# A change to a kernel

A Trainium2 kernel in raw Bass. Each change is traced through the code before it is run; then its result is given, and at the end why.

## The inputs

From the reference program:

~~~python
D_MODEL = 2048
BATCH = 1
SEQ = 256
DEPTH = 1
DEC_BATCH = 8
DEC_SEQ = 8
PAST_LEN = 2048
PAGE_SIZE = 128
ATT_HEADS = 8
HEAD_DIM = 128
D_ATT = ATT_HEADS * HEAD_DIM
D_CONV = D_MODEL - D_ATT
CONV_WIDTH = 3
DIL_PAIRS = ((128, 1), (512, 4), (2048, 16))
ATT_WINDOW = max(w for w, _ in DIL_PAIRS)
BAND_BLOCK = 128
ROPE_THETA = 10000.0
PEER_HEADS = 8
N_SUBKEYS = 128
N_EXPERTS = N_SUBKEYS * N_SUBKEYS
PEER_KEY_DIM = 256
PEER_TOPK = 16
PEER_TOKEN_BLOCK = 128
PLE_DIM = 256
DEEPNORM_ALPHA = (2.0 * DEPTH) ** 0.25
DEEPNORM_BETA = (8.0 * DEPTH) ** -0.25
LN_EPS = 1e-5
kernel_name = "hymba_dilated_conv_peer_decoder_step"
_drawn_inputs = setup_inputs
def setup_inputs(seed: int = 0) -> dict:
    key = jax.random.key(seed)
    ks = jax.random.split(key, 24)
    nrm = lambda k, shape, s: jax.random.normal(k, shape, jnp.float32) * s
    n_buf = min(ATT_WINDOW, PAST_LEN)
    d_in = 3 * D_ATT + 3 * D_CONV
    return {
        "x_prompt": nrm(ks[0], (BATCH, SEQ, D_MODEL), 1.0),
        "x_sample": nrm(ks[1], (DEC_BATCH, DEC_SEQ, D_MODEL), 1.0),
        "state_attn_k": nrm(ks[2], (DEPTH, DEC_BATCH, n_buf, ATT_HEADS, HEAD_DIM), 1.0),
        "state_attn_v": nrm(ks[3], (DEPTH, DEC_BATCH, n_buf, ATT_HEADS, HEAD_DIM), 1.0),
        "state_conv": nrm(ks[4], (DEPTH, DEC_BATCH, CONV_WIDTH - 1, D_CONV), 1.0),
        "p_prompt": nrm(ks[5], (DEPTH, BATCH, SEQ, PLE_DIM), 1.0),
        "p_sample": nrm(ks[6], (DEPTH, DEC_BATCH, DEC_SEQ, PLE_DIM), 1.0),
        "w_in": nrm(ks[7], (DEPTH, D_MODEL, d_in), D_MODEL ** -0.5),
        "w_conv": nrm(ks[8], (DEPTH, CONV_WIDTH, D_CONV), CONV_WIDTH ** -0.5),
        "w_out": nrm(ks[9], (DEPTH, D_MODEL, D_MODEL), D_MODEL ** -0.5 * DEEPNORM_BETA),
        "ln1_g": 1.0 + nrm(ks[10], (DEPTH, D_MODEL), 0.01),
        "ln1_b": nrm(ks[11], (DEPTH, D_MODEL), 0.01),
        "peer_wq": nrm(ks[12], (DEPTH, D_MODEL, PEER_HEADS * PEER_KEY_DIM), D_MODEL ** -0.5),
        "peer_subkeys": nrm(ks[13], (DEPTH, 2, N_SUBKEYS, PEER_KEY_DIM // 2), (PEER_KEY_DIM // 2) ** -0.5),
        "peer_u": nrm(ks[14], (DEPTH, N_EXPERTS, D_MODEL), D_MODEL ** -0.5),
        "peer_v": nrm(ks[15], (DEPTH, N_EXPERTS, D_MODEL), DEEPNORM_BETA),
        "ln2_g": 1.0 + nrm(ks[16], (DEPTH, D_MODEL), 0.01),
        "ln2_b": nrm(ks[17], (DEPTH, D_MODEL), 0.01),
        "ple_gate": nrm(ks[18], (DEPTH, D_MODEL, D_MODEL), D_MODEL ** -0.5),
        "ple_proj": nrm(ks[19], (DEPTH, PLE_DIM, D_MODEL), PLE_DIM ** -0.5),
    }
def setup_inputs(seed=0):
    import zlib
    import numpy as np
    out = dict(_drawn_inputs(seed))
    spreads = {}
    factors = {}
    for name, (base, spread) in spreads.items():
        noise = np.random.default_rng([zlib.crc32(name.encode()), seed]).standard_normal(out[name].shape)
        drawn = base * np.exp(spread * noise) if base else spread * noise
        out[name] = __import__('jax').numpy.asarray(drawn.astype(out[name].dtype))
    for name, factor in factors.items():
        out[name] = (out[name] * factor).astype(out[name].dtype)
    return out
~~~

## The kernel

This version passes the check below. Parts that the changes do not touch are left out, as marked.

~~~python
import concourse.bass as bass
from concourse import mybir
from contextlib import ExitStack
D = 2048
HEADS, DH = 8, 128
DA = HEADS * DH
DC = D - DA
TP, NB, NS = 256, 8, 8
TS = NB * NS
N = TS + TP
PAST = 2048
KT = D // 128
SCALE = float(DH) ** -0.5
ALPHA = 2.0 ** 0.25
EPS = 1e-5
TILES = [(0, TS), (TS, 128), (TS + 128, 128)]
PH, NK, TOPK = 8, 128, 16
NF = 2 * PH
# ... lines 19 to 27 left out
PARTS, OLD_P = 5, 3
KV_AT = (96, 112, 120, 48, 56, 64, 144)
KVS = len(KV_AT)
GAP = (1, 0, 1, 1, 0, 1, 1, 1)
SCOLS = GA * RA + TS + GB * RB
# ... lines 33 to 39 stand in the diff
VEC_ROWS = [(1, j) for j in range(PAIRS) if j not in PE_ROWS] + [(2, j) for j in range(PAIRS)]
R1, NPE = PAIRS - len(PE_ROWS), len(PE_ROWS)
# ... lines 42 to 47 stand in the diff
T_MID = [(t, g, g + (4 if t else 0)) for t in range(3) for g in range(4)]
OUT_BANKS = ((0, 1, 4, 5), (2, 3, 6, 7))
T_LAST = [(t, g, OUT_BANKS[t // 2][g]) for t in range(3) for g in range(4)]
BUILD_BANKS = (2, 3, 6, 7)
SCORES = [(t, g, 4 * (g % 2) + t - 1) for g in range(4) for t in (1, 2)] + [(0, g, g) for g in range(2)]
T_ROUNDS = [(T_ALL, 8), (T_MID, 4), (T_LAST, 4)]
def decoder_step(nc, x_p, x_s, st_k, st_v, k_parts, v_parts, st_c, p_p, p_s, w_in, w_conv, w_out, ln1_g, ln1_b,
# ... lines 55 to 64 left out
    KB = 1024
# ... lines 66 to 83 left out
    def at(name, shape, dt, off):
        used.append(name)
        return nc.alloc_sbuf_tensor_at(name, shape, dt, offset=BASE + off)
    raw = at("w_raw", [128, 2, KP, CW], f32, 0)
    whi = at("w_hi", [128, 2, KP, CW], f32r, 16 * KB)
# ... lines 89 to 94 stand in the diff
    ubuf = at("conv_u", [128, 8, ZW], f32, 72 * KB)
    zbuf = at("conv_z", [128, 8, ZW], f32, 72 * KB + 8 * ZW * 4)
    crow = at("conv_state_rows", [2 * NB, DC], f32, 72 * KB)
    kv = [at(f"cache_part{i}", [128, 2 * DA], f32, a * KB) for i, a in enumerate(KV_AT)]
    ln1 = at("ln1_gain_bias", [128, 2, D], f32, 48 * KB)
    qpt = at("peer_queries", [128, NF, N], f32, 64 * KB)
    gm = at("gate_matrix", [128, 2 * 128, NK], f32, 0)
    plew = at("ple_weights", [128, 2, D], f32, 0)
    ples = at("ple_out_early", [128, 3, D], f32, 16 * KB)
# ... lines 104 to 119 left out
    xt = at("x_tokens", [128, 3, D], f32, 128 * KB)
# ... lines 121 to 131 left out
    ring = [at(f"expert_rows{i}", [128, D], f32, (152 if i < DSLOT else 96 - 24) * KB + i * 8 * KB) for i in range(NSLOT)]
    xd2 = at("decode_out_tokens", [128, D], f32, 152 * KB)
    xt2 = at("prompt_out_tokens", [128, 2, D], f32, 0)
# ... lines 135 to 140 stand in the diff
    esta = at("one_hot_second", [128, 2, EG, NK], f32, 180 * KB)
    emov_l = at("one_hot_first_late", [128, 2, EG, NK], f32, 184 * KB)
    esta_l = at("one_hot_second_late", [128, 2, EG, NK], f32, 188 * KB)
# ... lines 144 to 148 left out
    top = at("top_values", [128, NF, TOPK], f32, S0)
    topi = at("top_keys", [128, NF, TOPK], u32, S0 + 1 * KB)
    topf = at("top_keys_f", [128, NF, TOPK], f32, S0 + 2 * KB)
    ctop = at("cand_top", [128, PH, TOPK], f32, S0 + 3 * KB)
    cidx = at("cand_index", [128, PH, TOPK], u32, S0 + 3 * KB + 512)
# ... lines 154 to 160 stand in the diff
    esel_p = at("prompt_expert_part", [128, 2, 2, PH, TOPK], f32, 93 * KB)
    C0 = 48 * KB
    cand_c = at("chunk_candidates", [128, 2, TOPK, TOPK], f32, C0)
    hot_c = at("chunk_one_hot", [128, 2, TOPK, TOPK], f32, C0 + 2 * KB)
    top_c = at("chunk_top_values", [128, 4, TOPK], f32, C0 + 4 * KB)
    topi_c = at("chunk_top_keys", [128, 4, TOPK], u32, C0 + 4 * KB + 256)
    topf_c = at("chunk_top_keys_f", [128, 4, TOPK], f32, C0 + 4 * KB + 512)
    cidx_c = at("chunk_cand_index", [128, 2, TOPK], u32, C0 + 4 * KB + 768)
    cint_c = at("chunk_cand_rank_int", [128, 2, 2, TOPK], u32, C0 + 5 * KB)
# ... lines 170 to 177 stand in the diff
    off = [M0]
    def small(name, shape, dt, size):
        n = size
        for s in shape[1:]:
            n *= s
        t = at(name, shape, dt, off[0])
        off[0] += (n + 31) // 32 * 32
        return t
    ident = small("identity", [128, 128], f32, 4)
    subT = small("subkeys_T", [128, 2, NK], f32, 4)
    iota = small("iota", [128, NK], f32, 4)
    mx = small("row_max", [128, 4], f32, 4)
# ... lines 190 to 205 left out
    mc_add = small("new_mask_add", [128, NB, TS], bf16, 2)
    mc_mul = small("new_mask_mul", [128, NB, TS], bf16, 2)
    qpad = small("q_padded", [128, HEADS, 32], f32, 4)
    osb = small("decode_out", [128, 2 * DH], f32, 4)
    assert BASE + off[0] <= 229344, off[0]
    off[0] = shared
    idx_p = small("experts", [128, 2, PAIRS], u32, 4)
    idx_d = small("experts_decode", [128, 64], u32, 4)
# ... lines 214 to 220 stand in the diff
    subn = at("subkeys_rows", [128, 2, 128], f32, 76 * KB + 512)
    ctx = ExitStack()
    with ctx:
        PS = ctx.enter_context(nc.psum_tensor("psum", [128, 8, 512], f32))
        sem = lambda name: ctx.enter_context(nc.semaphore(name))
# ... lines 226 to 230 left out
        tp_done, th_ready, tl_ready = sem("transposed"), sem("t_hi_ready"), sem("t_lo_ready")
        dec_T = sem("decode_T_spread")
        small_T, small_ok = sem("small_transposed"), sem("small_copied")
        dstep = sem("dve_step")
# ... lines 235 to 247 left out
        att_ok, att_hi, att_lo, conv_lo = sem("attention_done"), sem("attention_hi"), sem("attention_lo"), sem("conv_lo_ready")
        var_ok, std_ok = sem("ln_var_ready"), sem("ln_std_ready")
# ... lines 250 to 255 stand in the diff
        d_in = [sem(f"decode_row_slot{i}_in") for i in range(DSLOT)]
        p_in = [sem(f"transposed_row_slot{i}_in") for i in range(2)]
        pt_ps, pt_ok, pd_mm, pd_rd = (sem("row_block_T_psum"), sem("row_block_T_copied"), sem("row_products"),
                                      sem("row_dots_read"))
        idx_ok, u_free, d_free = sem("experts_known"), sem("prompt_row_done"), sem("decode_row_done")
# ... lines 261 to 270 stand in the diff
        vl_d, vd_used = sem("v_lo_dve"), sem("v_piece_used")
        y_rd = sem("prompt_sums_read")
        y_zero = sem("decode_sums_zeroed")
        dots, gelu_ok = sem("dots_ready"), sem("gelu_ready")
        pack_rd, pack_in = sem("pack_ready"), sem("packed_in")
# ... lines 276 to 282 left out
        def T_part(use, t, g, low):
            k4, (c0, r) = slice(4 * g, 4 * g + 4), TILES[t]
            if t == 0 and use != 1:
                return (dec2 if use == 2 else dec)[:, k4, TS * low:TS * (low + 1)]
            if use == 2:
                return (thi2, tlo2)[low][:, k4, c0 - TS:c0 - TS + r]
            return (thi, tlo)[low][:, k4, c0:c0 + r]
# ... lines 290 to 322 stand in the diff
        GELU_AT = 114
# ... lines 324 to 327 left out
        def _(sp):
            copied = [0]
            def copies(count):
                n = (PAST - NS) * DA // 128
                for _ in range(count):
                    i = copied[0]
                    copied[0] += 1
                    src, dst = ((kst, oks), (vst, ovs))[i // 8 % 2]
# ... lines 336 to 347 left out
            sp.dma_start(ident[:, :], c_ident).then_inc(xd_in, 16)
            sp.dma_start(xt[0:TS, 0, :], xs_v).then_inc(xd_in, 16)
            load_piece(w_in, 0, 0, 0)
            sp.dma_start(xt[:, 1:3, :], xp_v).then_inc(x_in, 16)
# ... lines 352 to 354 left out
            for dst, src in ((cosb, c_cos), (sinb, c_sin), (mp_add, c_mp_add), (mp_mul, c_mp_mul),
                             (ms_add, c_ms_add), (ms_mul, c_ms_mul), (mc_add, c_mc_add),
                             (mc_mul, c_mc_mul), (iota, c_iota)):
                sp.dma_start(dst[...], src).then_inc(c2_in, 16)
# ... lines 359 to 363 left out
            def load_part(n):
# ... lines 365 to 367 left out
                src = k_parts[b * PARTS + i] if i < PARTS else v_parts[b * PARTS + i - PARTS]
                sp.dma_start(kv[n % KVS][:, :], src).then_inc(kv_in[n % KVS], 16)
# ... lines 370 to 417 left out
            sp.dma_start(xt[:, 1:3, :], xp_v).then_inc(x_in, 16)
            sp.dma_start(xt[0:TS, 0, :], xs_v).then_inc(x_in, 16)
# ... lines 420 to 428 left out
            for c in range(4):
# ... lines 430 to 435 stand in the diff
            sp.dma_start(pnat[:, 1:3, :], pp_v).then_inc(ple_in, 16)
# ... lines 437 to 441 left out
            for m in range(PIECES):
# ... lines 443 to 446 left out
                if m == 3:
                    sp.wait_ge(ab_mm, GROUPS)
# ... lines 449 to 458 left out
            sp.wait_ge(al_ok, NK)
# ... lines 460 to 523 left out
        def _(act):
# ... lines 525 to 534 left out
            def transposed_hi(use, first=0, last=12):
                for n in range(first, last):
                    t, g, bank = T_ROUNDS[use][0][n]
# ... lines 538 to 602 left out
            for i in range(2):
                A(dec[:, 4 * i:4 * i + 4, 0:TS], att[:, 4 * i:4 * i + 4, 0:TS], ACT.Copy)
                A(thi[:, 4 * i:4 * i + 4, TS:N], att[:, 4 * i:4 * i + 4, TS:N], ACT.Copy).then_inc(att_hi, 1)
            next_hi()
            act.wait_ge(conv_m, 1)
            A(thi[:, 8:16, TS:N], ubuf[:, :, 0:TP], ACT.Copy).then_inc(conv_hi, 1)
            for b in range(NB):
                A(dec[:, 8:16, b * NS:(b + 1) * NS], ubuf[:, :, Z0 + 10 * b:Z0 + 10 * b + NS], ACT.Copy).then_inc(conv_hi, 1)
# ... lines 611 to 621 left out
            def score_copy(n):
                act.wait_ge(sc_psum, n + 1)
                t, g, bank = SCORES[n]
# ... lines 625 to 627 left out
                A(dst.rearrange("p a c -> p (a c)"), PS[:, bank, :], ACT.Copy).then_inc(sc_ok, 1)
# ... lines 629 to 645 left out
            def gate_exp(n, t):
# ... lines 647 to 678 stand in the diff
                    m.then_inc(act_step, 1)
                    links[0] += 1
                    act.wait_ge(act_step, links[0])
                    v = emov[:, g % 2, :, :].rearrange("p a c -> p (a c)")
                    A(v, v, ACT.Relu, bias=1.0, scale=-1.0).then_inc(act_step, 1)
# ... lines 684 to 690 stand in the diff
                A(gm[:, EG * g:EG * g + EG, :].rearrange("p a c -> p (a c)"), PS[:, build_bank(g), :], ACT.Copy).then_inc(ev_a, 1)
            def ple_T_copy(t):
                c0, r = TILES[t]
                act.wait_ge(pT_psum, t + 1)
                A(pT[:, :, c0:c0 + r], PS[:, 6 + t % 2, 0:256].rearrange("p (a c) -> p a c", a=2)[:, :, 0:r], ACT.Copy).then_inc(pT_ok, 1)
            def ple_copy(n):
                c, t = divmod(n, 3)
                r = TILES[t][1]
# ... lines 699 to 705 stand in the diff
                    if q == 0 and i > 0:
                        act.wait_ge(pd_mm, i)
                    dst = (tokT if i < 0 else rowT)[:, 4 * q:4 * q + 4, :]
                    A(dst.rearrange("p a c -> p (a c)"), PS[:, 4 + q % 2, :], ACT.Copy).then_inc(pt_ok, 1)
# ... lines 710 to 714 left out
            for i in range(NPE):
# ... lines 716 to 720 left out
                if i == 8:
# ... lines 722 to 758 stand in the diff
                    A(ghs[:, k % ST, :], gm[:, :, k], ACT.Copy).then_inc(ah_ok, 1)
# ... lines 760 to 762 left out
                if m == 0:
                    act.wait_ge(u_free, len(VEC_ROWS))
                A(vhi[m % HS][:, :], vrl[m % RL][:, :], ACT.Copy).then_inc(vh_ok, 1)
# ... lines 766 to 773 left out
            def sigmoids(c, bank):
# ... lines 775 to 777 left out
                A(gsig[0:TS, 0, :], PS[0:TS, bank, :], ACT.Copy).then_inc(gsum_a, 1)
# ... lines 779 to 788 left out
        def _(dve):
            V = nc.vector
            step = [0]
            def link(ins, base=None):
                step[0] += 1
                ins.then_inc(dstep, 1)
                dve.wait_ge(dstep, step[0] if base is None else base + step[0])
            def transposed_lo(use, first=0, last=12):
                for n in range(first, last):
                    t, g, bank = T_ROUNDS[use][0][n]
                    c0, r = TILES[t]
# ... lines 800 to 803 left out
            def prompt_out(h):
                dve.wait_ge(s_pv, h + 1)
                V.tensor_scalar(att[:, h, TS:N], PS[:, 4 + h % 2, 0:TP], 1.0, None, ALU.mult).then_inc(s_po, 1)
# ... lines 807 to 816 left out
            def rope(t):
                r = TILES[t][1]
                hd = 2 * HEADS
                src = (qkv_s[:, 0:2 * DA] if t == 0 else qkv_p[:, t - 1, 0:2 * DA]).rearrange("p (h d) -> p h d", h=hd)
# ... lines 821 to 1058 left out
            def top_candidates(sel, r, h1):
                h0 = 0
                _, top, topi, topf, ctop, cidx, _, _, _, cand, _ = sel
# ... lines 1062 to 1077 left out
            def top_ranks(sel, r, h1):
                h0 = 0
                _, _, _, _, ctop, cidx, cint, cflt, _, cand, _ = sel
# ... lines 1081 to 1090 left out
            def top_select(sel, r, h1, q):
                h0 = 0
                _, _, _, topf, _, _, _, cflt, esel, _, hot = sel
                full = [r, h1 - h0, TOPK, TOPK]
                fv = topf[0:r, 2 * h0:2 * h1, :].rearrange("p (h q) k -> p h q k", q=2)
                hv = hot[0:r, h0:h1, :, :]
                link(V.tensor_tensor(hv, cflt[0:r, q, h0:h1, :].unsqueeze(3).broadcast_to(full),
                                     iota[0:r, 0:TOPK].unsqueeze(1).unsqueeze(1).broadcast_to(full), ALU.is_equal))
                link(V.tensor_tensor(hv, hv, fv[:, :, q, :].unsqueeze(2).broadcast_to(full), ALU.mult))
                link(V.tensor_reduce(esel[0:r, q, h0:h1, :], hv, AX, ALU.add))
            def experts(n, t):
                hn = PH // 2 if t == 0 else PH
                tops, parts = head_values(t)
                g = gates[:, t, 0:hn * TOPK].rearrange("p (h k) -> p h k", h=hn)
                V.tensor_tensor(g, tops[:, 0:hn, :], tops[:, 0:hn, 0:1].broadcast_to([128, hn, TOPK]),
                                ALU.subtract).then_inc(g_sub, 1)
                e1, e2 = (parts[:, q, 0:hn, :].rearrange("p h k -> p (h k)") for q in range(2))
                if t != 1:
                    o = idx_d[:, :] if t == 0 else idx_p[:, t - 1, :]
                    link(V.scalar_tensor_tensor(out=o, in0=e1, scalar=float(NK), in1=e2, op0=ALU.mult, op1=ALU.add))
                if t == 2:
                    V.memset(mx[:, 0:1], 0.0).then_inc(idx_ok, 1)
                if t > 0:
                    V.memset(mx[:, 1:2], 0.0).then_inc(e_ok, 1)
            def gate_sums(n, t):
                hn = PH // 2 if t == 0 else PH
                g = gates[:, t, 0:hn * TOPK].rearrange("p (h k) -> p h k", h=hn)
                dve.wait_ge(g_exp, n + 1)
                sums = ctop if t == 0 else esum
                link(V.tensor_reduce(sums[:, 0:hn, 0], g, AX, ALU.add))
                link(V.reciprocal(sums[:, 0:hn, 1], sums[:, 0:hn, 0]))
                link(V.tensor_tensor(g, g, sums[:, 0:hn, 1:2].broadcast_to([128, hn, TOPK]), ALU.mult))
            def select(t, c):
                dve.wait_ge(sc_ok, 2 * c + t)
# ... lines 1125 to 1131 left out
                if t == 1:
                    V.memset(mx[:, 2:3], 0.0).then_inc(ch_ok, 1)
                    e1, e2 = (esel_p[:, 0, q, 2 * c:2 * c + 2, :].rearrange("p h k -> p (h k)") for q in range(2))
                    V.scalar_tensor_tensor(out=idx_p[:, 0, 2 * TOPK * c:2 * TOPK * (c + 1)], in0=e1, scalar=float(NK), in1=e2,
                                           op0=ALU.mult, op1=ALU.add).then_inc(idx_ok, 1)
# ... lines 1137 to 1141 left out
            select(2, 2)
            def prompt_dot(t, j):
# ... lines 1144 to 1150 stand in the diff
                dve.wait_ge(pd_mm, i + 1)
                if i > 0:
# ... lines 1153 to 1184 stand in the diff
                    if t == 1 and j % 6 == 0 and 1 <= j // 6 <= NPE:
# ... lines 1186 to 1208 stand in the diff
                if i < 64:
                    if i == 0:
                        dve.wait_ge(pack_in, 16)
                    V.scalar_tensor_tensor(out=g, in0=g, scalar=1.0, in1=ydec, op0=ALU.mult, op1=ALU.mult,
# ... lines 1213 to 1219 stand in the diff
                    dve.wait_ge(d_free, i)
                    V.scalar_tensor_tensor(out=ydec, in0=g, scalar=hdot[:, 0, i - 64:i - 63], in1=ydec,
                                           op0=ALU.mult, op1=ALU.add).then_inc(d_free, 1)
                if i == 63:
                    dve.wait_ge(d_free, 64)
                    V.memset(mx[:, 3:4], 0.0).then_inc(dots, 1)
            def moments(t, parts):
# ... lines 1227 to 1234 left out
            def centre(n, t, parts):
# ... lines 1236 to 1244 left out
                if t == 1:
                    V.memset(mx[:, 0:1], 0.0).then_inc(y_rd, 1)
            def finish(t):
                r = TILES[t][1]
                x = out_tile(t)
                V.scalar_tensor_tensor(out=x, in0=x, scalar=std[0:r, 1:2], in1=ln2[0:r, 1, :],
                                       op0=ALU.mult, op1=ALU.add).then_inc(ln_ok, 1)
            def decode_sums():
# ... lines 1253 to 1255 left out
                V.memset(mx[:, 2:3], 0.0).then_inc(xd_ok, 1)
# ... lines 1257 to 1262 left out
            for m in range(PIECES):
                k = m // 2
                if m % 2 == 0:
                    dve.wait_ge(ah_ok, k + 1)
                    V.tensor_tensor(gls[:, k % ST, :], gm[:, :, k], ghs[:, k % ST, :].bitcast(f32), ALU.subtract).then_inc(al_ok, 1)
# ... lines 1268 to 1302 left out
        def _(pe):
            MM, TR = nc.tensor.matmul, nc.tensor.transpose
            def transposes(use, first=0, last=12):
                plan, again = T_ROUNDS[use]
                for n in range(first, last):
                    t, g, bank = plan[n]
# ... lines 1309 to 1311 left out
                    for j in range(4):
                        src = out_tile(t) if use == 2 else xt[0:r, t, :]
# ... lines 1314 to 1510 left out
            pe.wait_ge(tl_ready, 24)
# ... lines 1512 to 1517 stand in the diff
                        m = MM(PS[64 * half:64 * half + r, bank, j * 128:(j + 1) * 128], qpt[:, f, c0:c0 + r],
                               subT[:, f % 2, :], start=True, stop=True)
                m.then_inc(sc_psum, 1)
            for c in range(4):
                pe.wait_ge(acc_free, 15 + c)
                if c >= 2:
                    pe.wait_ge(sc_ok, 2 * c - 2)
# ... lines 1525 to 1533 left out
            pe.wait_ge(sc_ok, 10)
            def part_transposes(n):
# ... lines 1536 to 1567 stand in the diff
                    m = MM(PS[:, build_bank(g), j * NK:(j + 1) * NK], seconds(g)[:, j, :], firsts(g)[:, j, :], start=True, stop=True)
                m.then_inc(ab_mm, 1)
            def row_block_T(i, q):
                if q >= 2:
                    pe.wait_ge(pt_ok, 4 * i + q + 3)
                if i < 0:
                    src = xt[:, 1, :]
                else:
                    src = prow[i % 2][:, :]
# ... lines 1577 to 1602 left out
            for n in range(12):
                c, t = divmod(n, 3)
                c0, r = TILES[t]
# ... lines 1606 to 1627 left out
            weight_transposes(0)
            pe.wait_ge(eT_ok, 2)
            pe.wait_ge(x_sc, 1)
            add_tokens(1, range(4)).then_inc(x_acc, 1)
            pe.wait_ge(aT_ok, 1)
            for g in range(GROUPS // 2):
                build(g)
# ... lines 1635 to 1651 stand in the diff
                    pe.wait_ge(al_ok, k + 1)
                pe.wait_ge(vl_d, m + 1)
                for t in range(2):
                    tc = slice(t * 128, (t + 1) * 128)
                    for c in range(2):
                        cc = slice(c * CW, (c + 1) * CW)
                        i = split_mm(PS[:, 4 * h + 2 * t + c, :], (ghs[:, k % ST, tc], gls[:, k % ST, tc]),
                                     (vhi[m % HS][:, cc], vlo[m % RL][:, cc]), False, k == NK - 1)
# ... lines 1660 to 1678 left out
def _rope_tables():
    import numpy as np
    half = DH // 2
# ... lines 1682 to 1756 left out
~~~

## The check

Each version is built for the chip and then run in the instruction-level simulator with its race detector on. The run must end, and the outputs must be finite and agree with the reference within bounds. A version can fail by a data race, a semaphore race, a deadlock, NaN or inf, wrong values, a read of memory that it has not written, or a refusal by the build. The simulator fills memory that was never written with NaN and refuses most reads of bytes that still belong to an earlier tile. The race detector takes semaphore waits and drains, with what follows from them, as order. Queue order serves between TensorE's matmuls and transposes, except in the row-tile case below; on another engine it does not order a compute instruction's write after an earlier compute instruction's read, whatever the distance. It also counts as data races, when nothing orders them, two engines on one PSUM bank and 32-partition quadrant, reads included; two matmuls from different row tiles of one tiling mode into one bank and quadrant; and two Pool instructions in which different Q7 cores both read or both write the same 16 partitions, the cores being counted from each operand's start partition. A wait on an engine's compute instruction covers its earlier compute instructions. Most reads of SBUF or PSUM bytes last written under another tensor's name are refused, padding included.

## Change 1, to the kernel above

~~~diff
--- before.py
+++ after.py
@@ -33,7 +33,7 @@
 ZW = 2 + TP + NB * (2 + NS)
 Z0 = 2 + TP
 IN_CHUNKS = (0, 1, 2, 3, 4, 5, 6, 7, 10, 11, 8, 9)
-NSLOT = 7
+NSLOT = 6
 DSLOT = 3
 PAIRS = PH * TOPK
 PE_ROWS = tuple(7 * i + 1 for i in range(18))
@@ -42,6 +42,7 @@
 HALF = D // 2
 EG = 4
 GROUPS = 2 * 128 // EG
+OPEN = GROUPS * 3 // 4
 PIECES = 2 * NK
 RL, HS, ST = 5, 3, 3
 T_ALL = [(t, g, (4 * t + g) % 8) for t in range(3) for g in range(4)]
@@ -89,6 +90,7 @@
     wlo = at("w_lo", [128, 2, KP, CW], f32r, 32 * KB)
     zrows = at("conv_rows_out", [2 + 2 * NB, DC], f32, 72 * KB + 8 * ZW * 4)
     sc0 = at("decode_peer_scores", [128, NF // 2, NK], f32, 40 * KB)
+    sc0b = at("decode_peer_scores_kept", [128, NF // 2, NK], f32, 76 * KB)
     cand0 = at("decode_candidates", [128, PH, TOPK, TOPK], f32, 64 * KB)
     hot0 = at("decode_one_hot", [128, PH, TOPK, TOPK], f32, 72 * KB)
     qkv_p = at("qkv_prompt", [128, 2, 3 * DA], f32, 48 * KB)
@@ -135,6 +137,7 @@
     prow = [at(f"transposed_expert_rows{i}", [128, D], f32, a * KB) for i, a in enumerate((72, 184))]
     rowT = at("expert_rows_T", [128, KT, 128], f32, 176 * KB)
     tokT = at("prompt_tokens_T", [128, KT, 128], f32, 64 * KB)
+    xb = at("second_half_tokens", [128, D], f32, 120 * KB)
     diag = at("dot_diagonal", [128, 128], f32, 80 * KB)
     esum = at("gate_sums", [128, PH, 2], f32, 54 * KB)
     emov = at("one_hot_first_gated", [128, 2, EG, NK], f32, 176 * KB)
@@ -154,7 +157,7 @@
     cint = at("cand_rank_int", [128, 2, PH, TOPK], u32, S0 + 4 * KB)
     cflt = at("cand_rank", [128, 2, PH, TOPK], f32, S0 + 5 * KB)
     esel = at("expert_part", [128, 2, PH, TOPK], f32, S0 + 6 * KB)
-    DECODE_SEL = (sc0[:, :, :], top, topi, topf, ctop, cidx, cint, cflt, esel, cand0, hot0)
+    DECODE_SEL = (sc0b[:, :, :], top, topi, topf, ctop, cidx, cint, cflt, esel, cand0, hot0)
     psc1 = at("first_peer_scores", [128, 2, 4, NK], f32, 56 * KB)
     psc2 = at("second_peer_scores", [128, 4, 4, NK], f32, 84 * KB)
     ctop_p = at("prompt_cand_top", [128, 2, PH, TOPK], f32, 92 * KB)
@@ -170,8 +173,12 @@
     cflt_c = at("chunk_cand_rank", [128, 2, 2, TOPK], f32, C0 + 5 * KB + 256)
     def chunk_sel(t, c):
         hs = slice(2 * c, 2 * c + 2)
-        return (psc1[:, c % 2, :, :] if t == 1 else psc2[:, c, :, :], top_c, topi_c, topf_c, ctop_p[:, t - 1, hs, :], cidx_c, cint_c, cflt_c,
-                esel_p[:, t - 1, :, hs, :], cand_c, hot_c)
+        if t == 1:
+            return (psc1[:, c % 2, :, :], top_c, topi_c, topf_c, ctop_p[:, 0, hs, :], cidx_c, cint_c, cflt_c,
+                    esel_p[:, 0, :, hs, :], cand_c, hot_c)
+        tops = ctop_p[:, 1, :, :].rearrange("p (a c) k -> p a c k", a=2)[:, :, c, :]
+        parts = esel_p[:, 1, :, :, :].rearrange("p q (a c) k -> p q a c k", a=2)[:, :, :, c, :]
+        return (psc2[:, c, :, :], top_c, topi_c, topf_c, tops, cidx_c, cint_c, cflt_c, parts, cand_c, hot_c)
     def head_values(t):
         return (ctop, esel) if t == 0 else (ctop_p[:, t - 1, :, :], esel_p[:, t - 1, :, :, :])
     M0 = 192 * KB
@@ -214,7 +221,7 @@
     gates = small("gates", [128, 3, 128], f32, 4)
     hdot = small("dots", [128, 3, 128], f32, 4)
     eT = small("expert_parts_T", [128, 2, 2, 128], f32, 4)
-    aT = small("expert_weights_T", [128, 128], f32, 4)
+    aT = small("expert_weights_T", [128, 2, 128], f32, 4)
     ghs = small("gate_matrix_hi", [128, ST, 2 * 128], f32r, 4)
     gls = small("gate_matrix_lo", [128, ST, 2 * 128], f32r, 4)
     assert BASE + off[0] <= 229344, off[0]
@@ -250,6 +257,7 @@
         ln_ok = sem("ln_done")
         ln1_in, ln2_in = sem("ln1_in"), sem("ln2_in")
         sc_psum, sc_ok = sem("scores_psum"), sem("scores_copied")
+        sc_kept = sem("decode_scores_kept")
         ch_ok = sem("chunk_selected")
         g_sub, g_exp = sem("gate_logits"), sem("gate_exp")
         u_in = [sem(f"row_slot{i}_in") for i in range(NSLOT)]
@@ -261,10 +269,11 @@
         e_ok, eT_ps, eT_ok = sem("expert_parts_ready"), sem("expert_parts_T"), sem("expert_parts_T_copied")
         a_ok, aT_ps, aT_ok = sem("weights_ready"), sem("weights_T"), sem("weights_T_copied")
         em_ok, es_a, es_d = sem("one_hot_first_ready"), sem("one_hot_second_act"), sem("one_hot_second_dve")
-        es_e, em_a = sem("one_hot_second_early"), sem("one_hot_first_act")
-        ab_mm, ev_a, ev_d = sem("gate_matrix_psum"), sem("gate_matrix_act"), sem("gate_matrix_dve")
+        em_a = sem("one_hot_first_act")
+        ab_mm, ev_a = sem("gate_matrix_psum"), sem("gate_matrix_act")
         act_step = sem("act_step")
         x_sc, x_acc = sem("x_scaled"), sem("x_in_sums")
+        xb_in, xa_in = sem("second_half_twice"), sem("first_half_twice")
         ple_out, ple_back = sem("ple_written"), sem("ple_read_back")
         v_raw = [sem(f"v_slot{i}_in") for i in range(RL)]
         ah_ok, al_ok, vh_ok = sem("gate_hi_ready"), sem("gate_lo_ready"), sem("v_hi_ready")
@@ -290,33 +299,22 @@
         slot_of = lambda n: (n + DSLOT) % NSLOT
         W_MAIN, W_GATE = (raw, whi, wlo), (graw, ghi, glo)
         ydec = xt[:, 0, :]
-        early = lambda g: GROUPS // 2 <= g < GROUPS * 3 // 4
-        by_dve = lambda g: g >= GROUPS * 3 // 4 and g % 4 == 3
-        deep = lambda g: g >= GROUPS // 2
+        deep = lambda g: g >= OPEN
+        first_act = lambda g: not deep(g)
+        second_act = lambda g: g < OPEN + 4 or g % 2 == 0
         def firsts(g):
             return (emov_l if deep(g) and g % 4 > 1 else emov)[:, g % 2, :, :]
         def seconds(g):
-            if early(g):
-                return gm[:, EG * g:EG * g + EG, :]
             return (esta_l if deep(g) and g % 4 > 1 else esta)[:, g % 2, :, :]
         def hots_free(g):
-            if g >= GROUPS // 2 + 4:
-                return g - 3
-            return GROUPS // 2 if deep(g) else g - 1
+            return g - 3 if g >= OPEN + 4 else OPEN if g >= OPEN + 2 else g - 1
         out_tile = lambda t: xd2[0:TS, :] if t == 0 else xt2[:, t - 1, :]
         def build_bank(g):
-            return BUILD_BANKS[g % 4] if g < GROUPS // 2 else BUILD_BANKS[g % 2]
-        def hots_act(g):
-            return sum(not by_dve(x) and not early(x) for x in range(g + 1))
-        def builds_act(g):
-            return sum(not by_dve(x) for x in range(g + 1))
-        def builds_dve(g):
-            return sum(by_dve(x) for x in range(g + 1))
-        first_act = lambda g: g < GROUPS // 2
-        def firsts_act(g):
-            return sum(first_act(x) for x in range(g + 1))
-        def firsts_dve(g):
-            return sum(not first_act(x) for x in range(g + 1))
+            return BUILD_BANKS[g % 2 if deep(g) else g % 4]
+        def seconds_act(g):
+            return sum(second_act(x) for x in range(g + 1))
+        def seconds_dve(g):
+            return sum(not second_act(x) for x in range(g + 1))
         U_AT = {(7 * i) // 4: i for i in range(64)}
         W_AT = {118 + (15 * i) // 8: 64 + i for i in range(64)}
         DECODE_AT = {**U_AT, **W_AT}
@@ -430,6 +428,11 @@
                 load_chunk(wq, c, 64 + c * PPC, 2 if c == 0 else 0, (2, 1, 2, 1))
             sp.wait_ge(ln_ok, 3)
             sp.dma_start(xt[TS:128, 0, :], xt[0:TS, 0, :]).then_inc(pack_in, 16)
+            for h in range(2):
+                sp.dma_start(xb[64 * h:64 * h + 64, :], xt[64:128, 2, :]).then_inc(xb_in, 16)
+            sp.wait_ge(tp_done, 24)
+            sp.wait_ge(xb_in, 32)
+            sp.dma_start(xt[64:128, 2, :], xt[0:64, 2, :]).then_inc(xa_in, 16)
             sp.wait_ge(w_lo_ready, 80)
             sp.dma_start(plew[:, :, :], wple_v).then_inc(ple_in, 16)
             sp.wait_ge(w_used, 80)
@@ -647,32 +650,35 @@
                 w = PAIRS // 2 if t == 0 else PAIRS
                 act.wait_ge(g_sub, n + 1)
                 A(gates[:, t, 0:w], gates[:, t, 0:w], ACT.Exp).then_inc(g_exp, 1)
-            def dots_gelu(n, t, w):
+            def dots_gelu(n, t, c0, w):
                 act.wait_ge(dots, n + 1)
-                A(hdot[:, t, 0:w], hdot[:, t, 0:w], ACT.Gelu).then_inc(gelu_ok, 1)
+                A(hdot[:, t, c0:c0 + w], hdot[:, t, c0:c0 + w], ACT.Gelu).then_inc(gelu_ok, 1)
             def parts_copy(n):
                 act.wait_ge(eT_ps, n + 1)
                 A(eT[:, n, :, :].rearrange("p a c -> p (a c)"), PS[:, n, 0:256], ACT.Copy).then_inc(eT_ok, 1)
             def weights_copy(n):
                 act.wait_ge(aT_ps, n + 1)
-                A(aT[:, :], PS[:, 2 + n, 0:128], ACT.Copy).then_inc(aT_ok, 1)
+                if n == 0:
+                    A(aT[:, 0, :], PS[:, 2, 0:128], ACT.Copy).then_inc(aT_ok, 1)
+                else:
+                    A(aT[:, 1, 64 * (n - 1):64 * n], PS[:, (3, 6)[n - 1], 0:64], ACT.Copy).then_inc(aT_ok, 1)
             links = [0]
             def one_hots(g):
                 n, c0 = g // (GROUPS // 2), EG * (g % (GROUPS // 2))
-                if early(g):
-                    act.wait_ge(pack_rd, 1)
-                elif g >= 2:
+                if g >= 2:
                     act.wait_ge(ab_mm, hots_free(g))
                 else:
                     act.wait_ge(u_free, R1)
                     act.wait_ge(pd_mm, NPE)
+                if g == OPEN + 2:
+                    act.wait_ge(pack_rd, 1)
                 for j in range(EG):
                     m = A(seconds(g)[:, j, :], iota[:, :], ACT.Abs, bias=eT[:, n, 1, c0 + j:c0 + j + 1], scale=-1.0)
                 m.then_inc(act_step, 1)
                 links[0] += 1
                 act.wait_ge(act_step, links[0])
                 v = seconds(g).rearrange("p a c -> p (a c)")
-                A(v, v, ACT.Relu, bias=1.0, scale=-1.0).then_inc(es_e if early(g) else es_a, 1)
+                A(v, v, ACT.Relu, bias=1.0, scale=-1.0).then_inc(es_a, 1)
                 if first_act(g):
                     for j in range(EG):
                         m = A(emov[:, g % 2, j, :], iota[:, :], ACT.Abs, bias=eT[:, n, 0, c0 + j:c0 + j + 1], scale=-1.0)
@@ -684,7 +690,7 @@
                     links[0] += 1
                     act.wait_ge(act_step, links[0])
                     for j in range(EG):
-                        m = A(emov[:, g % 2, j, :], emov[:, g % 2, j, :], ACT.Copy, scale=aT[:, c0 + j:c0 + j + 1])
+                        m = A(emov[:, g % 2, j, :], emov[:, g % 2, j, :], ACT.Copy, scale=aT[:, n, c0 + j:c0 + j + 1])
                     m.then_inc(em_a, 1)
             def build_copy(g):
                 act.wait_ge(ab_mm, g + 1)
@@ -699,7 +705,12 @@
                 act.wait_ge(ple_ps, n + 1)
                 A(ples[0:r, t, c * CW:(c + 1) * CW], PS[0:r, 6 + n % 2, :], ACT.Copy).then_inc(ple_ok, 1)
             def scale_tokens(t):
-                A(xt[:, t, :], xt[:, t, :], ACT.Copy, scale=ALPHA).then_inc(x_sc, 1)
+                if t == 1:
+                    A(xt[:, 1, :], xt[:, 1, :], ACT.Copy, scale=ALPHA).then_inc(x_sc, 1)
+                    return
+                act.wait_ge(xb_in, 32)
+                A(xt[0:64, 2, :], xt[0:64, 2, :], ACT.Copy, scale=ALPHA)
+                A(xt[64:128, 2, :], xb[64:128, :], ACT.Copy, scale=ALPHA).then_inc(x_sc, 1)
             def row_T_copies(i):
                 for q in range(4):
                     act.wait_ge(pt_ps, 4 * i + q + 5)
@@ -722,37 +733,43 @@
                     gate_exp(1, 2)
                 if i == 11:
                     parts_copy(1)
-            dots_gelu(0, 1, 128)
+            dots_gelu(0, 1, 0, 128)
             act.wait_ge(eT_ok, 2)
             weights_copy(0)
             scale_tokens(1)
             act.wait_ge(aT_ok, 1)
             act.wait_ge(ple_out, 32)
             one_hots(0)
+            A(sc0b[:, :, :], sc0[:, :, :], ACT.Copy).then_inc(sc_kept, 1)
             for g in range(GROUPS // 2):
                 if g + 1 < GROUPS // 2:
                     one_hots(g + 1)
                 build_copy(g)
-                if g == 12:
+                if g == GROUPS // 2 - 4:
                     gate_exp(2, 0)
-                if g >= GROUPS // 4 * 3 // 2:
-                    for x in range(2):
-                        one_hots(GROUPS // 2 + 2 * (g - GROUPS // 4 * 3 // 2) + x)
-            dots_gelu(1, 2, 128)
+                    dots_gelu(1, 2, 0, 64)
+            scale_tokens(2)
             weights_copy(1)
-            scale_tokens(2)
-            for g in range(GROUPS // 2, GROUPS):
-                if g + 3 < GROUPS and not by_dve(g + 3) and not early(g + 3):
-                    one_hots(g + 3)
-                if not by_dve(g):
-                    build_copy(g)
-            act.wait_ge(ev_a, builds_act(GROUPS - 1))
-            act.wait_ge(ev_d, builds_dve(GROUPS - 1))
+            act.wait_ge(aT_ok, 2)
+            one_hots(GROUPS // 2)
+            for g in range(GROUPS // 2, OPEN):
+                if g + 1 < OPEN:
+                    one_hots(g + 1)
+                build_copy(g)
+            for g in range(OPEN, OPEN + 4):
+                one_hots(g)
+            dots_gelu(2, 2, 64, 64)
+            weights_copy(2)
+            for g in range(OPEN, GROUPS):
+                build_copy(g)
+                if g + 4 < GROUPS and second_act(g + 4):
+                    one_hots(g + 4)
+            act.wait_ge(ev_a, GROUPS)
             act.wait_ge(pack_rd, 1)
             for m in range(PIECES):
                 k = m // 2
                 if m == GELU_AT:
-                    dots_gelu(2, 0, 64)
+                    dots_gelu(3, 0, 0, 64)
                 if m % 2 == 0:
                     if k >= ST:
                         act.wait_ge(vd_used, 2 * (k - ST) + 2)
@@ -1144,7 +1161,10 @@
                 n = VEC_ROWS.index((t, j))
                 g = ring[slot_of(n)][:, :]
                 dve.wait_ge(u_in[slot_of(n)], 16 * (n // NSLOT + 1))
-                V.scalar_tensor_tensor(out=g, in0=g, scalar=1.0, in1=xt[:, t, :], op0=ALU.mult, op1=ALU.mult,
+                if (t, j) == (2, 0):
+                    dve.wait_ge(xa_in, 16)
+                tokens = xb[:, :] if t == 2 and j >= 64 else xt[:, t, :]
+                V.scalar_tensor_tensor(out=g, in0=g, scalar=1.0, in1=tokens, op0=ALU.mult, op1=ALU.mult,
                                        accum_out=hdot[:, t, j:j + 1]).then_inc(u_free, 1)
             def pe_dot(i):
                 j = PE_ROWS[i]
@@ -1153,32 +1173,29 @@
                     dve.wait_ge(pd_rd, i)
                 V.scalar_tensor_tensor(out=diag[:, :], in0=PS[:, 2 + i % 2, 0:128], scalar=1.0, in1=ident[:, :], op0=ALU.mult,
                                        op1=ALU.mult, accum_out=hdot[:, 1, j:j + 1]).then_inc(pd_rd, 1)
-            def weigh(n, t, w):
+            def weigh(n, t, c0, w):
                 dve.wait_ge(gelu_ok, n + 1)
-                link(V.tensor_tensor(hdot[:, t, 0:w], hdot[:, t, 0:w], gates[:, t, 0:w], ALU.mult))
+                link(V.tensor_tensor(hdot[:, t, c0:c0 + w], hdot[:, t, c0:c0 + w], gates[:, t, c0:c0 + w], ALU.mult))
                 V.memset(mx[:, 2:3], 0.0).then_inc(a_ok, 1)
             def one_hots(g):
-                n, c0 = g // (GROUPS // 2), EG * (g % (GROUPS // 2))
-                dve.wait_ge(aT_ok, n + 1)
+                c0 = EG * (g - GROUPS // 2)
+                dve.wait_ge(aT_ok, 3)
                 dve.wait_ge(ab_mm, hots_free(g))
                 for j in range(EG):
                     c = c0 + j
-                    m = V.tensor_scalar(firsts(g)[:, j, :], iota[:, :], eT[:, n, 0, c:c + 1], aT[:, c:c + 1], ALU.is_equal, ALU.mult)
+                    m = V.tensor_scalar(firsts(g)[:, j, :], iota[:, :], eT[:, 1, 0, c:c + 1], aT[:, 1, c:c + 1], ALU.is_equal, ALU.mult)
                 m.then_inc(em_ok, 1)
-                if by_dve(g):
-                    for j in range(EG):
-                        m = V.tensor_scalar(seconds(g)[:, j, :], iota[:, :], eT[:, n, 1, c0 + j:c0 + j + 1], None, ALU.is_equal)
-                    m.then_inc(es_d, 1)
-            def build_copy(g):
-                dve.wait_ge(ab_mm, g + 1)
-                V.tensor_scalar(gm[:, EG * g:EG * g + EG, :].rearrange("p a c -> p (a c)"), PS[:, build_bank(g), :], 1.0, None,
-                                ALU.mult).then_inc(ev_d, 1)
+                if not second_act(g):
+                    V.tensor_tensor(seconds(g), iota[:, :].unsqueeze(1).broadcast_to([128, EG, NK]),
+                                    eT[:, 1, 1, c0:c0 + EG].unsqueeze(2).broadcast_to([128, EG, NK]),
+                                    ALU.is_equal).then_inc(es_d, 1)
             decode_sel = (DECODE_SEL, 128, PH // 2)
             after_dot = {1: {8: lambda: select(1, 3), 16: lambda: experts(0, 1), 24: lambda: gate_sums(0, 1),
                              32: lambda: select(2, 3), 44: lambda: experts(1, 2), 56: lambda: gate_sums(1, 2)},
                          2: {8: lambda: top_keys(*decode_sel), 16: lambda: top_keys_rest(*decode_sel),
                              24: lambda: top_candidates(*decode_sel), 32: lambda: top_ranks(*decode_sel),
-                             40: lambda: top_select(*decode_sel, 0), 48: lambda: top_select(*decode_sel, 1)}}
+                             40: lambda: top_select(*decode_sel, 0), 48: lambda: top_select(*decode_sel, 1),
+                             54: lambda: experts(2, 0), 72: lambda: weigh(1, 2, 0, 64), 80: lambda: gate_sums(2, 0)}}
             for t in (1, 2):
                 for j, row in enumerate(r for r in VEC_ROWS if r[0] == t):
                     prompt_dot(*row)
@@ -1186,23 +1203,21 @@
                         pe_dot(j // 6 - 1)
                     if j in after_dot[t]:
                         after_dot[t][j]()
-                    if t == 2 and j == 64:
-                        experts(2, 0)
-                        gate_sums(2, 0)
+                    if t == 2 and j == 80:
                         V.memset(mx[:, 1:2], 0.0).then_inc(pack_rd, 1)
-                    if t == 2 and j == 0:
-                        dve.wait_ge(sc_ok, 10)
+                    if t == 2 and j == 63:
+                        dve.wait_ge(u_free, R1 + 64)
+                        V.memset(mx[:, 3:4], 0.0).then_inc(dots, 1)
+                    if t == 2 and j == 7:
+                        dve.wait_ge(sc_kept, 1)
                     if t == 2 and j == 4:
-                        weigh(0, 1, 128)
+                        weigh(0, 1, 0, 128)
                 dve.wait_ge(u_free, R1 if t == 1 else len(VEC_ROWS))
                 dve.wait_ge(pd_rd, NPE)
                 V.memset(mx[:, 3:4], 0.0).then_inc(dots, 1)
-            weigh(1, 2, 128)
-            for g in range(GROUPS // 2, GROUPS + 3):
-                if g < GROUPS:
-                    one_hots(g)
-                if g - 3 >= GROUPS // 2 and by_dve(g - 3):
-                    build_copy(g - 3)
+            weigh(2, 2, 64, 64)
+            for g in range(OPEN, GROUPS):
+                one_hots(g)
             def decode_op(i):
                 g = ring[i % DSLOT][:, :]
                 dve.wait_ge(d_in[i % DSLOT], 16 * (i // DSLOT + 1))
@@ -1213,7 +1228,7 @@
                                            accum_out=hdot[:, 0, i:i + 1]).then_inc(d_free, 1)
                 else:
                     if i == 64:
-                        weigh(2, 0, 64)
+                        weigh(3, 0, 0, 64)
                         V.tensor_scalar(ydec[0:TS, :], ydec[0:TS, :], ALPHA, None, ALU.mult)
                         V.memset(ydec[TS:128, :], 0.0).then_inc(y_zero, 1)
                         dve.wait_ge(y_zero, 1)
@@ -1512,6 +1527,14 @@
             def peer_scores(n):
                 t, g, bank = SCORES[n]
                 c0, r = TILES[t]
+                if t == 2:
+                    for half in range(2):
+                        for j in range(4):
+                            f, x0 = 4 * g + 2 * half + j % 2, c0 + 64 * (j // 2)
+                            m = MM(PS[64 * half:64 * half + 64, bank, j * 128:(j + 1) * 128], qpt[:, f, x0:x0 + 64],
+                                   subT[:, j % 2, :], start=True, stop=True)
+                    m.then_inc(sc_psum, 1)
+                    return
                 for half in range(2 if t == 0 else 1):
                     for j in range(4):
                         f = 4 * g + j + 8 * half
@@ -1536,32 +1559,41 @@
                 pe.wait_ge(e_ok, n + 1)
                 src = head_values(n + 1)[1]
                 for q in range(2):
-                    m = TR(PS[:, n, q * 128:(q + 1) * 128], src[:, q, :, :].rearrange("p h k -> p (h k)"), ident[:, :])
+                    if n == 0:
+                        m = TR(PS[:, 0, q * 128:(q + 1) * 128], src[:, q, :, :].rearrange("p h k -> p (h k)"), ident[:, :])
+                        continue
+                    for a in range(2):
+                        for half in range(2):
+                            c0 = q * 128 + a * 64
+                            m = MM(PS[64 * half:64 * half + 64, 1, c0:c0 + 64],
+                                   src[:, q, 4 * a:4 * a + 4, :].rearrange("p h k -> p (h k)"),
+                                   ident[:, 64 * half:64 * half + 64], start=True, stop=True)
                 m.then_inc(eT_ps, 1)
             def weight_transposes(n):
                 pe.wait_ge(a_ok, n + 1)
-                TR(PS[:, 2 + n, 0:128], hdot[:, n + 1, :], ident[:, :]).then_inc(aT_ps, 1)
+                if n == 0:
+                    TR(PS[:, 2, 0:128], hdot[:, 1, :], ident[:, :]).then_inc(aT_ps, 1)
+                    return
+                for half in range(2):
+                    m = MM(PS[64 * half:64 * half + 64, (3, 6)[n - 1], 0:64], hdot[:, 2, 64 * (n - 1):64 * n],
+                           ident[:, 64 * half:64 * half + 64], start=True, stop=True)
+                m.then_inc(aT_ps, 1)
             def evacuated(g):
-                if by_dve(g):
-                    pe.wait_ge(ev_d, builds_dve(g))
-                else:
-                    pe.wait_ge(ev_a, builds_act(g))
+                pe.wait_ge(ev_a, g + 1)
             def add_tokens(t, cs):
                 for c in cs:
                     m = MM(PS[:, OUT_BANKS[t - 1][c], :], ident[:, :], xt[:, t, c * CW:(c + 1) * CW], start=True, stop=False)
                 return m
             def build(g):
                 if first_act(g):
-                    pe.wait_ge(em_a, firsts_act(g))
+                    pe.wait_ge(em_a, g + 1)
                 else:
-                    pe.wait_ge(em_ok, firsts_dve(g))
-                if by_dve(g):
-                    pe.wait_ge(es_d, builds_dve(g))
-                elif early(g):
-                    pe.wait_ge(es_e, g - GROUPS // 2 + 1)
+                    pe.wait_ge(em_ok, g - OPEN + 1)
+                if second_act(g):
+                    pe.wait_ge(es_a, seconds_act(g))
                 else:
-                    pe.wait_ge(es_a, hots_act(g))
-                back = 4 if g < GROUPS // 2 + 2 else 2
+                    pe.wait_ge(es_d, seconds_dve(g))
+                back = 4 if g < OPEN + 2 else 2
                 if g >= back:
                     evacuated(g - back)
                 for j in range(EG):
@@ -1635,17 +1667,20 @@
             pe.wait_ge(ev_a, GROUPS // 2)
             weight_transposes(1)
             pe.wait_ge(aT_ok, 2)
-            for g in range(GROUPS // 2, GROUPS):
+            for g in range(GROUPS // 2, OPEN):
                 build(g)
-                if g == GROUPS // 2 + 3:
+            pe.wait_ge(ev_a, OPEN)
+            weight_transposes(2)
+            pe.wait_ge(aT_ok, 3)
+            for g in range(OPEN, GROUPS):
+                build(g)
+                if g == OPEN + 3:
                     pe.wait_ge(x_sc, 2)
                     add_tokens(2, (2, 3)).then_inc(x_acc, 1)
             for i in range(2):
                 evacuated(GROUPS - 2 + i)
                 a = add_tokens(2, (i,))
             a.then_inc(x_acc, 1)
-            pe.wait_ge(ev_a, builds_act(GROUPS - 1))
-            pe.wait_ge(ev_d, builds_dve(GROUPS - 1))
             for m in range(PIECES):
                 k, h = m // 2, m % 2
                 if h == 0:
~~~

### Trace

1. Diff in order.
 - `NSLOT` goes from 7 to 6, which drops the ring slot at 120 KB. `OPEN` = 48 is new.
 - `sc0b` (76 KB, 4 KB) joins, and `DECODE_SEL` reads it.
 - `xb` (120 KB, 8 KB) joins.
 - `chunk_sel` for t=2 uses interleaved views of `ctop_p` and `esel_p`.
 - `aT` doubles. Semaphores `sc_kept`, `xb_in`, `xa_in` are added, `es_e` and `ev_d` removed.
 - The group helpers are rewritten.
 - SP adds three copies among `xt[:,2]` and `xb`.
 - ACT: sliced gelu, three weight copies, reordered one-hots and builds.
 - DVE: `xb` for j >= 64, an extra `dots`, moved callbacks, no build copies.
 - PE: split scores, split transposes, three weight transposes.

2. Is the new pair layout consistent? For t=2, `f = 4g+2*half+j%2` and `x0 = c0+64*(j//2)`, so partition 64*half+tok holds head 2g+half, and column block 2a+q holds token half a, key half q. The selection treats a as its head index. `tops` places it at a*4+c, so list entries 0..63 belong to tokens 0..63 and 64..127 to the second half. The dots must then see tokens 0..63 on both partition halves, then 64..127. `xt[64:128,2]` receives `xt[0:64,2]`, and both halves of `xb` receive `xt[64:128,2]`. This agrees.

3. The transposes: `src[:, q, 4a:4a+4]` is stationary [128,64] and `ident[:, 64*half:+64]` is moving, giving out[m,n] = src[64*half+n, m] at partitions 64*half, columns q*128+a*64. So `eT` has partition (half,c,k) and column token. `weight_transposes(1)` and `(2)` give the same partition order for `aT[:,1,0:64]` and `[:,1,64:128]`. The contraction is K=128 in every case and only output columns differ, so these are column tiles. The Trainium skill's TensorE page puts a 64-row output at its start partition. Single start=True matmuls cover every byte later read.

4. SP copies. Both `xb` copies follow `ln_ok` 3 and count to 32. SP waits `tp_done` 24 (two rounds of 12) and `xb_in` 32 before overwriting `xt[64:128,2]`. Could DVE read early? It waits `xa_in` 16 at (2,0), and that DMA was issued after `xb_in` 32, so `xb` is covered too. Could PE still read tile 2? The 24 groups of transposes are complete by count; the increment itself is in omitted lines. Later PE uses `xt[:,1]` for tokens and `xt[:,2]` only after `x_sc` 2.

5. `scale_tokens(2)` now runs while DVE is in j >= 64. DVE waits `u_free` R1+64 after j=63, then raises `dots` to 2. ACT reaches the scaling after `dots_gelu(1)`. From j=64 `tokens` is `xb`, which ACT only reads. The writes to `xt[:,2]` are clear. Gelu touches `hdot[:,2,0:64]`, while DVE accumulators write 64 upward.

6. Memory under `gm`: 512 bytes per token, so group g covers 2g KB. Groups 0..31 fill 0..64 KB, 32..47 fill 64..96, 48..63 fill 96..128. `sc0` at 40 KB falls to g=20, before which ACT copied it to `sc0b`; `act_step` waits in `one_hots(0)` cover the earlier score writes, and later ones cover the copy's read. `sc0b` lies in `prow[0]` (72..80 KB), whose last use is closed by `pd_mm` NPE in `one_hots(0)`. `hot0` starts at 72 KB, but decode uses four heads, 72..76 KB, so there is no overlap. DVE waits `sc_kept` at j=7, before `top_keys` at j=8.

7. Groups 32..47 overwrite `cand0`, `hot0`, `sc0b`, `psc2`, `ctop_p`, `esel_p`. ACT gets there after `weights_copy(1)`, from `a_ok` 2 raised at j=72. Decode selection ends at j=48, and prompt values were consumed in t=1 and by the transposes behind `eT_ok` 2. Ring slots (96..120) and `xb` fall to groups 48 upward, which need `aT_ok` 3, after all rows.

8. One-hot buffers. g=48: `hots_free` = 47 releases g=46's slot. g=49: 48. g=50 and 51: 48, in the late buffers, with ACT waiting `pack_rd`, raised at j=80 after `gate_sums(2,0)`. g=52: 49, releasing g=48. g=63: 60, releasing g=59 (same late buffer and parity). Counts: `em_ok` g-47; `es_a` counts all below 52 then evens; `es_d` counts 53, 55, ..., 63. ACT issues 52, 54, ... after copies 48, 50, ..., in order.

9. Deadlock check. DVE j=54 raises `g_sub` 3 and j=63 raises `dots` 2. ACT consumes both at g=28. DVE waits `gelu_ok` 2 at j=72 and `g_exp` 3 at j=80, both behind that point. ACT's `one_hots(50)` waits `pack_rd`, which needs DVE at j=80 only. `dots` 3 then leads to gelu, `a_ok` 3, PE, `weights_copy(2)`, `aT_ok` 3, DVE one-hots 48 on. No cycle: build 50 waits `ev_a` 49, and ACT copies after issuing 48..51. The decode gelu waits `dots` 4, raised at i=63.

10. PSUM. Weights use banks 2, 3, 6. Bank 3 is taken after `ev_a` 32, bank 6 after `ev_a` 48. Groups from 48 use banks 2 and 3 with a distance of two. `add_tokens(2,(2,3))` enters banks 6 and 7 after `aT_ok` 3; banks 2 and 3 follow `evacuated(62)` and `(63)`. Dropping the `ev_d` waits removes nothing, since all copies are now ACT's.

11. Ring: `slot_of(n)` = (n+3)%6 gives 3, 4, 5, 0, and n=237 sits in slot 0 instead of 2. DVE's wait 16*(n//6+1) fits. The Pool lines that gather prompt and decode rows are left out, as is what occupied 120..128 KB at `ln_ok` 3. The printed `kv` part there was attention's. `aT` adds 512 bytes under an assert whose total cannot be formed. The odd-group `tensor_tensor` has two SBUF inputs from partition 0, legal on VectorE.

12. Nothing printed fails. The riskiest access is ACT rewriting `xt[:,2]` amid the second token half; `dve.wait_ge(u_free, R1 + 64)` before `dots`, with the switch to `xb`, closes it. Remaining doubt is the omitted Pool waits and the early write at 120 KB. The forecast is a pass.

Verdict before the run: it passes the check (chance of passing: 75 in 100).

### Result

The version passed the check. It also gave the right result on a Trainium2 chip.

## Why change 1 passed

A near version failed with a data race:

~~~text
RaceCondition: Single-core race (core 0)
WRITE(gate_matrix_69) without proper synchronization with prior op READ(decode_peer_scores_53) which is DVE instruction #984, but this WRITE is only synchronized with DVE instructions through #939.
Prior Instruction I-7555 : DVE MaxIndex wait:S[dve_step]>=293 out=[dt.uint32@top_keys_133_set+8:[[256, 128], [1, 8]]] in=[dt.float32@top_values_132_set+8:[[256, 128], [1, 8]], dt.float32@decode_peer_scores_53_set:[[1024, 128], [1, 128]]] 
[cut]
~~~

From that version to this one:

~~~diff
--- before.py
+++ after.py
@@ -91,4 +91,5 @@
     zrows = at("conv_rows_out", [2 + 2 * NB, DC], f32, 72 * KB + 8 * ZW * 4)
     sc0 = at("decode_peer_scores", [128, NF // 2, NK], f32, 40 * KB)
+    sc0b = at("decode_peer_scores_kept", [128, NF // 2, NK], f32, 76 * KB)
     cand0 = at("decode_candidates", [128, PH, TOPK, TOPK], f32, 64 * KB)
     hot0 = at("decode_one_hot", [128, PH, TOPK, TOPK], f32, 72 * KB)
@@ -157,5 +158,5 @@
     cflt = at("cand_rank", [128, 2, PH, TOPK], f32, S0 + 5 * KB)
     esel = at("expert_part", [128, 2, PH, TOPK], f32, S0 + 6 * KB)
-    DECODE_SEL = (sc0[:, :, :], top, topi, topf, ctop, cidx, cint, cflt, esel, cand0, hot0)
+    DECODE_SEL = (sc0b[:, :, :], top, topi, topf, ctop, cidx, cint, cflt, esel, cand0, hot0)
     psc1 = at("first_peer_scores", [128, 2, 4, NK], f32, 56 * KB)
     psc2 = at("second_peer_scores", [128, 4, 4, NK], f32, 84 * KB)
@@ -257,4 +258,5 @@
         ln1_in, ln2_in = sem("ln1_in"), sem("ln2_in")
         sc_psum, sc_ok = sem("scores_psum"), sem("scores_copied")
+        sc_kept = sem("decode_scores_kept")
         ch_ok = sem("chunk_selected")
         g_sub, g_exp = sem("gate_logits"), sem("gate_exp")
@@ -739,4 +741,5 @@
             act.wait_ge(ple_out, 32)
             one_hots(0)
+            A(sc0b[:, :, :], sc0[:, :, :], ACT.Copy).then_inc(sc_kept, 1)
             for g in range(GROUPS // 2):
                 if g + 1 < GROUPS // 2:
@@ -1206,6 +1209,6 @@
                         dve.wait_ge(u_free, R1 + 64)
                         V.memset(mx[:, 3:4], 0.0).then_inc(dots, 1)
-                    if t == 2 and j == 0:
-                        dve.wait_ge(sc_ok, 10)
+                    if t == 2 and j == 7:
+                        dve.wait_ge(sc_kept, 1)
                     if t == 2 and j == 4:
                         weigh(0, 1, 0, 128)
~~~

The weak place is `sc0` at 40 KB. `gm` takes 2 KB a group, so groups 20 and 21 overwrite it. In the earlier passing kernel ACT ran `gate_exp(2, 0)` at `g == 12`. That waits for `g_sub` 3, which DVE raised at j = 64, after the decode selection of j = 8 to 48. The change moves it to `GROUPS // 2 - 4`, group 28, so those two groups no longer wait for the selection.

`A(sc0b[:, :, :], sc0[:, :, :], ACT.Copy).then_inc(sc_kept, 1)` replaces that order. DVE waits for `sc_kept` at j = 7 and then reads `sc0b`. Later `act_step` waits order ACT's read of `sc0` before `gm` replaces it. `sc0b`, at 76 KB, meets groups 38 and 39, behind the group-28 wait for `g_sub` 3.

The near version lacks the copy: its MaxIndex reads `decode_peer_scores` while a `gate_matrix` write is ordered only through DVE #939, before #984. The `gm` group is likely 20 or 21, and the last DVE point known to ACT likely the `a_ok` of j = 4; the message names neither. The rule is the checker's: a write needs a wait that covers the earlier read on another engine. The addresses come from the code.

The trace in hindsight. The forecast was right. Step 6 decided it: it put `sc0` under group 20 and found the copy to `sc0b`, before which no `gm` write reaches 40 KB. It did not say that moving `gate_exp(2, 0)` from group 12 to group 28 is what made the copy necessary, and step 12 named `xt[:,2]` as riskiest instead.

Step 4 leaned on omitted lines for the `tp_done` increment, and step 11 for the Pool gathers, the earlier use of 120 KB and the space total. The passing run settles those doubts for the checker, and the separate chip run gave the right result.

To carry over. When a change moves a wait to a later trip of a loop that overwrites memory, list each buffer overwritten by the trips between the old place and the new one, and find what now orders the other engine's reads of it.
